# A change to a kernel

A Trainium2 kernel in raw Bass. Each change is traced through the code before it is run; then its result is given, and at the end why.

## The inputs

From the reference program:

~~~python
D_MODEL = 1024
BATCH = 1
SEQ = 512
DEPTH = 1
GLA_HEADS = 4
GLA_DK = 128
GLA_DV = 256
GLA_GATE_RANK = 16
GLA_TAU = 16.0
GLA_CHUNK = 64
NSA_HEADS = 8
NSA_GROUPS = 2
NSA_REP = NSA_HEADS // NSA_GROUPS
NSA_DH = 64
NSA_CMP_LEN = 32
NSA_CMP_STRIDE = 16
NSA_SLC_LEN = 64
NSA_N_SEL = 16
NSA_WINDOW = 512
NSA_Q_BLOCK = 128
D_FF = 2816
RMS_EPS = 1e-6
NEG = -1e30
GLA_QK_W = GLA_HEADS * GLA_DK
GLA_V_W = GLA_HEADS * GLA_DV
NSA_Q_W = NSA_HEADS * NSA_DH
NSA_KV_W = NSA_GROUPS * NSA_DH
NSA_GATE_W = NSA_HEADS * 3
IN_SPLITS = (GLA_QK_W, GLA_QK_W, GLA_V_W, GLA_V_W, GLA_GATE_RANK,
             NSA_Q_W, NSA_KV_W, NSA_KV_W, NSA_KV_W, NSA_KV_W, NSA_KV_W, NSA_KV_W,
             NSA_GATE_W, D_MODEL, D_MODEL)
IN_WIDTH = 4 * GLA_QK_W // 2 + 2 * GLA_V_W + GLA_GATE_RANK + NSA_Q_W + 6 * NSA_KV_W + NSA_GATE_W + 2 * D_MODEL
CHUNK = 64
MIX_WIDTH = D_MODEL
CONV_A_WIDTH = D_MODEL // 4
CONV_A_K = 3
CONV_B_WIDTH = D_MODEL // 4
CONV_B_K = 31
SB_HEAD_DIM = 64
def setup_inputs(seed=0):
    out = dict(first_inputs(seed))
    for name, value in second_inputs(seed + 1).items():
        if name != "x":
            out[name + "_2"] = value
    return out
def setup_inputs(seed=0):
    import zlib
    import numpy as np
    out = dict(_drawn_inputs(seed))
    spreads = {}
    factors = {'nsa_cmp_pe_k': 8.0,
     'g_attn_2': 4.689,
     'b_conv_b_2': 64.0,
     'ln_b_g_2': 64.0,
     'ln_b_b_2': 64.0,
     'g_ffn_2': 24.55,
     'g_final_2': 8.075}
    for name, (base, spread) in spreads.items():
        noise = np.random.default_rng([zlib.crc32(name.encode()), seed]).standard_normal(out[name].shape)
        drawn = base * np.exp(spread * noise) if base else spread * noise
        out[name] = jnp.asarray(drawn.astype(out[name].dtype))
    for name, factor in factors.items():
        out[name] = (out[name] * factor).astype(out[name].dtype)
    return out
~~~

## The kernel

This version passes the check below. Parts that the changes do not touch are left out, as marked.

~~~python
from collections import defaultdict
from contextlib import ExitStack
import numpy as np
import concourse.bass as bass
from concourse import mybir
F32 = mybir.dt.float32
F32R = mybir.dt.float32r
U32 = mybir.dt.uint32
ALU = mybir.AluOpType
ACT = mybir.ActivationFunctionType
AXX = mybir.AxisListType.X
P = 128
S = 512
D = 1024
TT = S // P
KD = D // P
RMS_EPS = 1e-6
LN_EPS = 1e-5
NEG = -1e30
GLA_H, DK, DV, RANK, TAU, CHUNK = 4, 128, 256, 16, 16.0, 64
NCH = S // CHUNK
NH, NG, DH = 8, 2, 64
REP = NH // NG
CL, CS = 32, 16
NCMP = (S - CL) // CS + 1
D_FF, D_FF2 = 2816, 4096
CW, KA, KB = 256, 3, 31
SLOPES = 2.0 ** (-8.0 * (np.arange(NH) + 1) / NH)
SBH = 8
FILLS = [(1, 3, 6), (1, 4), (1, 4), (0, 2, 4)]
SCALED_BY_ACT = (3,)
PACE = 2
AHEAD = 4
PIECES = (2, 4, 3, 2)
FILL2_STEPS = (0, 3, 6, 9, 12, 15, 20, 24, 30, 36, 37)
_w = dict(gq=512, gk=512, gv=1024, gr=1024, ga=16, nq=512, kc=128, vc=128, ks=128, vs=128, kw=128,
          vw=128, gate=24, mg=1024, mn=1024)
OFF1 = dict(zip(_w, np.cumsum([0] + list(_w.values()))[:-1].tolist()))
_w2 = dict(ab=256, ac=256, ah=256, glu=512, q=512, k=512, v=512)
OFF2 = dict(zip(_w2, np.cumsum([0] + list(_w2.values()))[:-1].tolist()))
CH = 1024
def cols(start, n):
    return list(range(start, start + n))
def groups_of(n, sizes):
    out, at = [], 0
    for s in sizes:
        out.append((at, s))
        at += s
# ... lines 49 to 55 stand in the diff
    def by_column(layer, w, c, nk=KD):
        here = CH // nk
        for a in range(0, len(c), here):
            out[layer].append((layer, w, 0, nk, c[a:a + here]))
    def by_row(layer, w, c, row0, nk):
        here = CH // len(c)
        for a in range(0, nk, here):
            out[layer].append((layer, w, row0 + a * P, min(here, nk - a), c))
    o = OFF1
    for n in range(2):
        by_row("gla v", "w_in", cols(o["gv"] + 512 * n, 512), 0, KD)
    for h in range(GLA_H):
        by_column("gla qk", "w_in", cols(o["gq"] + DK * h, DK) + cols(o["gk"] + DK * h, DK))
    by_row("nsa v gates", "w_in", cols(o["vs"], P) + cols(o["vw"], P) + cols(o["gate"], 24) + cols(o["ga"], RANK), 0, KD)
    by_column("nsa kc vc", "w_in", cols(o["kc"], P) + cols(o["vc"], P))
    by_column("gla r", "w_in", cols(o["gr"], D))
    by_column("nsa ks kw", "w_in", cols(o["ks"], P) + cols(o["kw"], P))
    for j in range(REP):
        by_column("nsa q", "w_in", cols(o["nq"] + DH * j, DH) + cols(o["nq"] + DH * (REP + j), DH))
    by_column("merge gates", "w_in", cols(o["mg"], D) + cols(o["mn"], D))
    by_column("proj gla", "w_proj_gla", cols(0, D))
    by_column("proj nsa", "w_proj_nsa", cols(0, D), 4)
    for n in range(2):
        by_row("out", "w_out", cols(512 * n, 512), 0, KD)
    for f in range(D_FF // P):
        by_column("up 1", "w_ffn_gate", cols(P * f, P))
        by_column("up 1", "w_ffn_up", cols(P * f, P))
    for t0, nt in FFN1_GROUPS:
        for n in range(2):
            by_row("down 1", "w_ffn_down", cols(512 * n, 512), P * t0, nt)
    o = OFF2
    by_column("glu 2", "w_in_2", cols(o["glu"], 512))
    by_row("v 2", "w_in_2", cols(o["v"], 512), 0, KD)
    for f in range(4):
        by_column("qk 2", "w_in_2", cols(o["q"] + P * f, P) + cols(o["k"] + P * f, P))
    by_column("ac ah 2", "w_in_2", cols(o["ac"], 512))
    by_column("ab 2", "w_in_2", cols(o["ab"], 256))
    for n in range(2):
        by_row("out 2", "w_out_2", cols(512 * n, 512), 0, KD)
    by_column("up 2", "w_ff1_2", cols(0, D_FF2))
    for t0, nt in FFN2_GROUPS:
        for n in range(2):
            by_row("down 2", "w_ff2_2", cols(512 * n, 512), P * t0, nt)
    return out
CHUNKS = []
def plan():
    return CHUNKS
_vec = [("norm_mix_pre", 8), ("norm_ffn_pre", 8), ("g_attn_2", 8), ("g_ffn_2", 8), ("gla_b_alpha", 4),
        ("gla_norm_g", 2), ("b_conv_b_2", 2), ("ln_b_g_2", 2), ("ln_b_b_2", 2)]
VEC, NVEC = {}, 0
for _name, _n in _vec:
    VEC[_name] = (NVEC, _n)
    NVEC += _n
_con = [("ident", P), ("eps", 2), ("gla_mask", P), ("upper", P), ("block", P), ("before", P), ("ones", P),
        ("dist", S), ("cmp_dist", TT * NCMP), ("cmp_mask", TT * 32),
        ("q_scale", REP), ("slopes", NH), ("minus_slopes", NH)]
CON, NCON = {}, 0
for _name, _n in _con:
    CON[_name] = (NCON, _n)
    NCON += _n
def constants():
    p, c = np.arange(P)[:, None], np.arange(P)[None, :]
    out = np.zeros((P, NCON), np.float32)
    def put(name, a):
        o, n = CON[name]
        out[:, o:o + n] = np.broadcast_to(a, (P, n))
    put("ident", p == c)
    put("gla_mask", (p <= c) & (p // CHUNK == c // CHUNK))
    put("upper", -1.0 * (p >= c))
    put("block", np.where(p < c, 0.0, NEG))
    put("before", p < c)
    put("ones", 1.0)
    put("eps", np.array([RMS_EPS, LN_EPS]))
    key = np.arange(S)[None, :] - (S - P)
    put("dist", np.where(key <= p, key - p, NEG))
    t = p + P * np.arange(TT)[None, :]
    end = CS * np.arange(NCMP) + CL - 1
    seen = end[None, None, :] <= t[:, :, None]
    put("cmp_dist", np.where(seen, end[None, None, :] - t[:, :, None], NEG).reshape(P, -1))
    m = np.zeros((P, TT, 32))
# ... lines 136 to 150 left out
o_squared o_sumsq o_rs o_normed r_sig og_made gate_exp gate_d load_w1k load_w1v load_pek load_pev load_w2k load_w2v
# ... lines 152 to 167 left out
    def place(self, name, at, shape, dt=F32):
# ... lines 169 to 285 left out
def rstd_index(stage, i, which=1):
# ... lines 287 to 293 left out
class Order:
# ... lines 295 to 299 left out
    def wait_ge(self, name, value):
        if self.covered.get(name, 0) < value:
            self.covered[name] = value
            self.queue.wait_ge(self.k.sem[name], value)
# ... lines 304 to 309 left out
    def bring(self, most):
        end = min(len(CHUNKS), self.split + most)
        while self.split < end:
            n = self.split
            if n in GUESTS:
                if GUESTS[n][0] not in self.guests:
                    return
            elif n in BEFORE and BEFORE[n] not in self.freed:
                return
            self.split += 1
            self.split_chunk(n, SIZES[n], self.freed.get(BEFORE.get(n)))
# ... lines 321 to 325 left out
    def by_column(self, layer, evacuate, n_tiles, src="h", nk=KD, width=P, f0=0):
        f = 0
        while f < n_tiles:
            n = self.next_chunk(layer)
            here = len(CHUNKS[n][4]) // width
            for w in range(here):
# ... lines 332 to 335 left out
                if w == here - 1:
                    self.freed[n] = t
                self.bring(PACE)
# ... lines 339 to 347 left out
    def second_halves(self, stage):
        self.turn(stage, TT - 1)
        self.h_from = ("norm", stage)
        for evacuate, f, n in self.held:
# ... lines 352 to 356 left out
            self.bring(PACE)
    def by_row(self, layer, evacuate, nk, src="h", halves=(0, 1), tile_by_tile=False, tag=(), late=(), begun=0):
# ... lines 359 to 362 left out
        for n, i in order:
# ... lines 364 to 381 left out
            for n, i, (t, *_) in first:
# ... lines 383 to 387 left out
                self.bring(PACE)
# ... lines 389 to 397 left out
    def run(self):
# ... lines 399 to 407 left out
        self.ffn(1, FFN1_GROUPS, self.up1, self.down1_out)
# ... lines 409 to 437 left out
    def rows_phase(self):
# ... lines 439 to 442 left out
        self.bring(NRAW)
        self.turn(0, 1)
        self.bring(1)
        self.h_from = ("norm", 0)
        for i in range(TT):
            if i + 2 < TT:
                self.x0_scaled(i + 2)
            next(tiles)
# ... lines 451 to 456 left out
    def gla_phase(self):
# ... lines 458 to 466 left out
        for n, _ in enumerate(self.by_row("gla v", self.gv_out, KD, halves=(1,))):
            if n < 3:
                next(front)
        finish(front)
        for h in range(GLA_H):
            front = self.gla_front(h + 1) if h + 1 < GLA_H else iter(())
            if h == GLA_H - 1:
                self.load_w1_k()
            for n, _ in enumerate(self.gla_head(h)):
                next(rest if n in FILLS[h] else front, None)
            finish(front)
        finish(rest)
    def compression_phase(self):
        self.compression_begin()
        def late_fills():
            yield from self.by_column("gla r", self.gr_out, 2, f0=KD - 2)
            yield from self.by_column("nsa q", self.nq_out, REP)
        late = late_fills()
        for x in range(2):
            self.cmp_windows(x)
        for x in range(2):
            next(late)
            if x:
                self.cmp_project(0)
            self.cmp_hidden(x)
            self.cmp_silu(x)
        next(late)
        self.cmp_project(1)
        finish(late)
    def piece_tile(self, layer, evacuate, f, src):
        n, t = self.next_chunk(layer), self.t
        self.t += 1
        for j in range(KD):
            self.column_piece(t, (evacuate.__name__, f), n, j, src)
            if j == 1 and self.open_gate:
                self.gate_log(*self.open_gate)
            if j == 3 and self.open_gate:
                self.gate_inverse(*self.open_gate)
                self.open_gate = None
            if j in (2, 5):
                self.bring(1)
            if j == KD - 1:
                evacuate(f, t)
                self.freed[n] = t
            yield
    def merge_pieces(self):
        for f in range(KD):
            self.og_split(f)
            yield from self.piece_tile("merge gates", self.mg_out, f, "h")
            self.open_gate = "mg", f
        for f in range(KD):
            yield from self.piece_tile("proj gla", self.pg_out, f, "og")
            if f == KD - 1:
                self.freed["og"] = self.t - 1
            yield from self.piece_tile("merge gates", self.mn_out, f, "h")
            self.open_gate = "mn", f
        self.gate_log(*self.open_gate)
        self.gate_inverse(*self.open_gate)
    def nsa_phase(self):
        self.nsa_begin()
        pieces = self.merge_pieces()
        def fill(n):
            for _ in range(n):
                next(pieces, None)
        def values(u, scores):
            i, b = KEY_UNITS[u]
            self.key_turn(u, 0)
            next(scores, None)
            fill(PIECES[2])
            for kb in range(i + 1):
                if kb < i:
                    self.key_turn(u, kb + 1)
                if kb:
                    fill(PIECES[3])
                self.key_value(u, kb)
                next(scores, None)
            if b == 1:
                self.nsa_out(i)
        def scores(u):
            for j in range(REP):
                self.key_score(u, j)
                if j:
                    self.key_prob(u, j - 1)
# ... lines 550 to 564 stand in the diff
                values(u - 1, here)
            if b == 0:
                self.cmp_turn(i)
                next(here, None)
                fill(PIECES[2])
                self.cmp_value(i)
            finish(here)
        self.key_weigh(len(KEY_UNITS) - 1)
        fill(PIECES[1])
        values(len(KEY_UNITS) - 1, iter(()))
        finish(pieces)
    def merge_phase(self):
        self.wide_linear()
        free_at = self.t
        for f, _ in enumerate(self.by_column("proj nsa", self.pn_out, KD, src="on", nk=4)):
            self.mixed_split(f, free_at)
        self.h_from = ("mixed",)
    def up1(self, g, t0, nt):
        for j in range(2 * t0 if g else AHEAD, 2 * (t0 + nt)):
            yield from self.by_column("up 1", self.up_out if j % 2 else self.gate_out, 1, f0=j // 2)
    def up2(self, g, t0, nt):
        done = 0 if g else AHEAD
        yield from self.by_column("up 2", self.ff_out, nt - done, f0=t0 + done)
    def ffn(self, layer, groups, up, down_out):
        self.ffn_begin(layer)
        if layer == 1:
            first = [(self.up_out if j % 2 else self.gate_out, j // 2) for j in range(AHEAD)]
        else:
            first = [(self.ff_out, f) for f in range(AHEAD)]
        finish(self.first_halves(f"up {layer}", 2 * layer - 1, first))
        self.second_halves(2 * layer - 1)
        for g in range(len(groups) + 1):
            if g < len(groups):
                finish(up(g, *groups[g]))
            else:
                self.last_up = self.t
                self.exp_ln_tables()
            if g:
                t0, nt = groups[g - 1]
                last = g == len(groups)
                rows = self.by_row(f"down {layer}", down_out, nt, src=("f", layer, t0, g - 1), tile_by_tile=last,
                                   tag=(g - 1,), late=(2, 3) if last and layer == 1 else ())
                for n, _ in enumerate(rows):
                    if last and layer == 1 and n in (5, 6):
                        self.turn(2, n - 5)
    def softplus(self, h):
        for n in range(len(SB_UNITS)):
            self.sb_scores(h, n)
            yield
            self.sb_logs(h, n)
            yield
    def stick(self, h):
        for n in range(len(SB_UNITS)):
            self.sb_sums(h, n)
            yield
            if n:
                self.sb_values(h, n - 1)
                yield
        self.sb_values(h, len(SB_UNITS) - 1)
        if h % 2:
            self.sb_out(h)
            self.cats_made.append(4 + h // 2)
        yield
    def second_mixers(self):
        self.second_begin()
        self.cats_made = []
        def conv_b():
            for f in range(2):
                for j in range(KB):
                    self.conv_b_tap(f, j)
                    yield
        def norm_b():
            for step in range(5):
                self.norm_b_step(step)
                if step == 4:
                    self.cats_made += [2, 3]
                    self.exp_ln_tables()
                yield
        on_vector, norm = conv_b(), norm_b()
        glu = self.first_halves("glu 2", 2, [(self.glu_out, f) for f in range(4)])
        rows = self.by_row("v 2", self.v2_out, KD, halves=(0,))
        self.down1_late(2)
        next(glu)
        next(glu)
# ... lines 649 to 654 stand in the diff
        self.second_halves(2)
        for _ in rows:
            for _ in range(6):
                next(on_vector, None)
        tiles_qk = self.by_column("qk 2", self.qk2_out, 8)
        for _ in range(4):
            next(tiles_qk)
            for _ in range(3):
                next(on_vector, None)
        def rest():
            for _ in range(2):
                yield next(tiles_qk)
            yield from self.by_column("ac ah 2", self.ac_out, 2)
            yield from self.by_column("ac ah 2", self.ah_out, 2)
            for _ in range(2):
                yield next(tiles_qk)
            for f in range(2):
                for j in range(KA):
                    self.conv_a_tap(f, j)
            yield from self.by_column("ab 2", self.ab_out, 2)
        self.one_linear_bank()
        fills2 = rest()
        finish(self.softplus(0))
        unsplit = list(range(KD))
        free_at = None
        def split_cat():
            for f in [f for f in unsplit if f in self.cats_made]:
                unsplit.remove(f)
                self.cat_order.append(f)
                self.cat_split(f, len(self.cat_order), free_at)
                yield
        step = 0
        for h in range(SBH):
            ahead = self.softplus(h + 1) if h + 1 < SBH else iter(())
            for _ in self.stick(h):
                next(ahead, None)
                if step in FILL2_STEPS:
                    if next(fills2, "done") == "done":
                        free_at = self.t
                elif free_at is not None:
                    next(split_cat(), None)
                step += 1
                for _ in range(2):
                    if next(on_vector, "done") == "done" and step % 2:
                        next(norm, None)
                        break
            finish(ahead)
        finish(fills2, on_vector, norm)
        free_at = self.t
        self.wide_linear()
        finish(split_cat())
        self.h_from = ("cat",)
    def nothing(self, *_):
        pass
    setup = first_load = a_turn = x0_squares = residual = scale = turn = split_chunk = nothing
    column_tile = column_half = column_piece = row_tile = gate_log = gate_inverse = nothing
    gla_begin = gla_gate_in = gla_gate_sum = gla_gate_exp = gla_attn = gla_kd = gla_update = gla_state = nothing
    gla_out = gla_norm = load_w1_k = compression_begin = cmp_windows = cmp_hidden = cmp_silu = cmp_project = nothing
    nsa_begin = cmp_score = cmp_softmax = cmp_turn = cmp_value = key_score = key_prob = key_weigh = nothing
    key_turn = key_value = nsa_out = og_split = mixed_split = out_begin = ffn_begin = exp_ln_tables = nothing
    second_begin = conv_a_tap = conv_b_tap = norm_b_step = one_linear_bank = wide_linear = nothing
    sb_scores = sb_logs = sb_sums = sb_values = sb_out = cat_split = final_gain = end = nothing
    def gv_out(self, n, i, t): pass
    def qk_out(self, f, t): pass
    def nv_out(self, n, i, t): pass
    def cv_out(self, f, t): pass
    def gr_out(self, f, t): pass
    def nk_out(self, f, t): pass
    def nq_out(self, f, t): pass
    def mg_out(self, f, t): pass
    def mn_out(self, f, t): pass
    def pg_out(self, f, t): pass
    def pn_out(self, f, t): pass
    def ow_out(self, n, i, t):
        if n == 1:
            self.turn_behind(1, i, t)
    def gate_out(self, f, t): pass
    def up_out(self, f, t): pass
    def ff_out(self, f, t): pass
    def down1_out(self, g, n, i, t):
        if n == 1 and g == len(FFN1_GROUPS) - 1:
            self.residual(2, i, t)
            self.scale(2, i, t)
    def down1_late(self, i):
        for n in range(2):
            self.down1_out(len(FFN1_GROUPS) - 1, n, i, self.tile("down1_out", len(FFN1_GROUPS) - 1, n, i))
# ... lines 741 to 751 left out
class Listing(Order):
# ... lines 753 to 758 left out
    def bring(self, most):
        pass
# ... lines 761 to 769 left out
def place_chunks():
# ... lines 771 to 773 left out
    for n in REGULAR:
        s = next(s for s in turns if s not in OG_SLOTS or n > last_og)
# ... lines 776 to 805 left out
class SyncProgram(Order):
# ... lines 807 to 842 left out
    def compression_begin(self):
        k = self.k
        self.wait_ge("o_normed", 2 * GLA_H)
        self.wait_ge("og_made", KD - 2)
# ... lines 847 to 875 left out
class TensorProgram(Order):
# ... lines 877 to 906 left out
    def input_ready(self, src, j, i=TT - 1):
# ... lines 908 to 918 left out
        else:
            _, layer, t0, _ = src
            self.wait_ge("f_lo_made", (layer - 1) * (D_FF // P) + t0 + j + 1)
# ... lines 922 to 1123 left out
                                  k.nsa_k[rows, b, 0:P * (i + 1)], start=True, stop=True).then_inc(k.sem["key_raw"], 1)
# ... lines 1125 to 1210 left out
class ScalarProgram(Order):
# ... lines 1212 to 1319 left out
    def gr_out(self, f, t):
        self.wait_ge("og_made", KD - 2 if f == KD - 2 else f - 1 if f > 1 else 0)
# ... lines 1322 to 1357 left out
    def f_high(self, f, g, groups, down):
        k = self.k
        at = f - groups[g][0] - (D_FF // P if down == "down2_out" else 0)
# ... lines 1361 to 1363 left out
    def up_out(self, f, t):
        g = group_of(FFN1_GROUPS, f)
        self.wait_ge("lin_dve", self.k.dve_count[t])
        self.f_high(f, g, FFN1_GROUPS, "down1_out")
    def ff_out(self, f, t):
        k = self.k
        g = group_of(FFN2_GROUPS, f)
        at = D_FF // P + f
# ... lines 1372 to 1376 left out
    def down1_out(self, g, n, i, t):
        if g == len(FFN1_GROUPS) - 1:
# ... lines 1379 to 1486 left out
    def og_split(self, f):
        k = self.k
        self.wait_ge("og_made", f + 1)
# ... lines 1490 to 1554 left out
class VectorProgram(Order):
# ... lines 1556 to 1575 left out
    def residual(self, stage, i, t):
# ... lines 1577 to 1587 left out
        for n in range(2):
            a, x = k.acc[:, i, HALVES[n]], k.x1[:, i, HALVES[n]]
            here = t - 1 + n
            of = self.bank("tile", here)[:, :] if stage == 1 else a
            made, done = ("lin_dve", k.dve_count[here]) if stage == 1 else ("resid", residual_count(2, i, n) - 1)
# ... lines 1593 to 1683 left out
                                                ALU.mult).then_inc(k.sem["o_normed"], 1)
# ... lines 1685 to 1716 left out
    def up_out(self, f, t):
        k = self.k
        g = group_of(FFN1_GROUPS, f)
# ... lines 1720 to 1723 left out
        self.f_low(f, g, FFN1_GROUPS[g][0])
    def ff_out(self, f, t):
        k = self.k
        g = group_of(FFN2_GROUPS, f)
        at = D_FF // P + f
# ... lines 1729 to 1731 left out
        self.f_low(at, g, D_FF // P + FFN2_GROUPS[g][0])
# ... lines 1733 to 1778 left out
        x = k.x1[:, i, HALVES[n]]
        self.wait_ge("lin_done", t + 1)
        self.tt(x, x, self.bank("tile", t)[:, :], ALU.add).then_inc(k.sem["lin_dve"], 1)
        super().ow2_out(n, i, t)
    def cmp_windows(self, x):
        k = self.k
        self.wait_ge("o_normed", 2 * GLA_H)
        self.wait_ge("load_pev" if x else "load_pek", 16)
        self.wait_ge("lin_act", self.by_act("cv_out", x))
        for half in range(2):
            blocks = k.kc_vc[:, x, :].rearrange("p (n l) -> p l n", l=CS)[:, :, half:half + NCMP]
            own = slice(CS * half, CS * half + CS)
            self.tt(k.windows[:, x, own, :], blocks, k.pe_t[:, x, own].unsqueeze(2).broadcast_to([P, CS, NCMP]),
                    ALU.add).then_inc(k.sem["win_made"], 1)
    def cmp_silu(self, x):
        k = self.k
        a, b, c = (k.hid[:, n, 0:NCMP] for n in range(3))
        self.wait_ge("hid_exp", x + 1)
        self.nc.vector.tensor_scalar(b, a, 1.0, None, ALU.add).then_inc(k.sem["hid_made"], 1)
        self.wait_ge("hid_made", 3 * x + 1)
        self.nc.vector.reciprocal(b, b).then_inc(k.sem["hid_made"], 1)
        self.wait_ge("hid_made", 3 * x + 2)
        self.tt(c, self.bank("hid", x)[:, 0:NCMP], b, ALU.mult).then_inc(k.sem["hid_made"], 1)
    def cmp_project(self, x):
        k = self.k
        bank = self.bank("cmp", x)
        self.wait_ge("cmp_kv", x + 1)
        if x == 0:
            self.nc.vector.tensor_copy(k.kc_t[:, 0:NCMP], bank[:, 0:NCMP]).then_inc(k.sem["kc_made"], 1)
            return
        self.wait_ge("v4_zero", 1)
        for r in range(REP):
            self.nc.vector.tensor_copy(k.v4[32 * r:32 * r + NCMP, :, DH * r:DH * r + DH],
                                       bank[32 * r:32 * r + NCMP, 0:P].rearrange("p (g d) -> p g d", g=NG)).then_inc(
                k.sem["v4_made"], 1)
    def cmp_score(self, i):
        k = self.k
        c = QUERY_TILES.index(i)
        distance = k.C("cmp_dist").rearrange("p (i n) -> p i n", n=NCMP)[:, i, :]
        self.wait_ge("pc_zero", 1)
        self.wait_ge("pc_turned", c)
        for g in range(NG):
            self.wait_ge("cmp_raw", 2 * c + g + 1)
            raw = self.bank("cmp_score", i, g)[:, 0:REP * NCMP].rearrange("p (h n) -> p h n", n=NCMP)
            self.tt(k.pc[:, REP * g:REP * (g + 1), 0:NCMP], raw, distance.unsqueeze(1).broadcast_to([P, REP, NCMP]),
                    ALU.add).then_inc(k.sem["cmp_dve"], 1)
    def cmp_softmax(self, i):
        k = self.k
        c = QUERY_TILES.index(i)
        made = k.sem["cmp_dve"]
        p = k.pc[:, :, 0:NCMP]
        mx, sm, wt = (k.sc[:, n, 32:40] for n in range(3))
        seen = k.C("cmp_mask").rearrange("p (i n) -> p i n", n=32)[:, i, 0:NCMP]
        def over_keys(a):
            return a.unsqueeze(2).broadcast_to([P, NH, NCMP])
        self.wait_ge("cmp_dve", 10 * c + 2)
        self.nc.vector.tensor_reduce(mx, p, AXX, ALU.max).then_inc(made, 1)
        self.wait_ge("cmp_dve", 10 * c + 3)
        self.tt(p, p, over_keys(mx), ALU.subtract).then_inc(made, 1)
        self.wait_ge("cmp_dve", 10 * c + 4)
        self.tt(p, p, over_keys(k.C("slopes")), ALU.mult).then_inc(made, 1)
        self.wait_ge("cmp_exp", c + 1)
        self.nc.vector.tensor_reduce(sm, p, AXX, ALU.add).then_inc(made, 1)
        self.wait_ge("cmp_dve", 10 * c + 6)
        self.nc.vector.reciprocal(wt, sm).then_inc(made, 1)
        self.wait_ge("cmp_dve", 10 * c + 7)
        self.wait_ge("gate_d", 2 * i + 2)
        self.tt(wt, wt, k.nsa_g[:, :, :].rearrange("p i (h b) -> p i h b", b=3)[:, i, :, 0], ALU.mult).then_inc(made, 1)
        self.wait_ge("cmp_dve", 10 * c + 8)
        self.tt(p, p, over_keys(wt), ALU.mult).then_inc(made, 1)
        self.wait_ge("cmp_dve", 10 * c + 9)
        self.tt(p, p, seen.unsqueeze(1).broadcast_to([P, NH, NCMP]), ALU.mult).then_inc(made, 1)
    def cmp_turn(self, i):
        k = self.k
        c = QUERY_TILES.index(i)
        self.wait_ge("pc_turned", c + 1)
        self.wait_ge("cmp_o", c)
        self.nc.vector.tensor_copy(k.pc_t[:, :, :].rearrange("p g q -> p (g q)"), self.bank("pc", i)[:, 0:2 * P]).then_inc(
            k.sem["pc_t_made"], 1)
    def key_score(self, u, j):
# ... lines 1859 to 1864 stand in the diff
            c = 8 * (u % 2) + REP * g + j
            self.wait_ge("key_raw", NH * u + NG * j + g + 1)
            self.nc.vector.tensor_tensor_reduce(probs_of(k, u, REP * g + j), self.bank("score", u, j, g)[:, 0:width],
                                                k.C("dist")[:, S - width:S], -float(SLOPES[REP * g + j]), 3e38, ALU.add,
                                                ALU.min, k.sc[:, 0, c:c + 1]).then_inc(k.sem["key_max"], 1)
    def key_weigh(self, u):
        k = self.k
        i, b = KEY_UNITS[u]
        c0 = 8 * (u % 2)
        sm, wt = k.sc[:, 1, c0:c0 + NH], k.sc[:, 2, c0:c0 + NH]
        gates = k.nsa_g[:, :, :].rearrange("p i (h b) -> p i h b", b=3)[:, i, :, 1 + b]
        self.wait_ge("key_exp", NH * u + NH)
        self.nc.vector.reciprocal(wt, sm).then_inc(k.sem["key_w"], 1)
        self.wait_ge("key_w", 2 * u + 1)
        self.wait_ge("gate_d", 2 * i + 2)
        self.tt(wt, wt, gates, ALU.mult).then_inc(k.sem["key_w"], 1)
        self.wait_ge("key_w", 2 * u + 2)
        for head in range(NH):
            if head % REP not in SCALED_BY_ACT:
                p = probs_of(k, u, head)
                self.nc.vector.tensor_scalar(p, p, wt[:, head:head + 1], None, ALU.mult).then_inc(
                    k.sem["p_scaled_dve"], 1)
    def key_turn(self, u, kb):
        k = self.k
        at = KEY_BEFORE[u] + kb
        self.wait_ge("p_turned", NG * at + 2)
        if at > 1:
            self.wait_ge("pv_done", NG * (at - 1))
        self.nc.vector.tensor_copy(k.turned_at[1][at % 2], self.bank("turned", at, 1)[:, :]).then_inc(k.sem["pt_dve"], 1)
    def nsa_out(self, i):
        k = self.k
        c = QUERY_TILES.index(i)
        o = self.bank("nsa_o", i)[:, :].rearrange("p (f q) -> p f q", f=REP)
        at = (slice(None), slice(None), slice(P * i, P * i + P))
        self.wait_ge("on_hi_made", c + 1)
        self.tt(k.on_lo[at], o, k.on_hi[at].bitcast(F32), ALU.subtract).then_inc(k.sem["on_lo_made"], 1)
    def og_split(self, f):
        k = self.k
        if f % 2:
            self.wait_ge("og_hi_made", f + 1)
            hi, lo = k.og_of(f)
            self.tt(lo, k.o_gla[:, f, :], hi.bitcast(F32), ALU.subtract).then_inc(k.sem["og_lo_dve"], 1)
    def mixed_split(self, f, t):
        k = self.k
        if f not in MIXED_BY_POOL:
            self.wait_ge("mx_hi", f + 1)
            self.tt(k.h_lo[:, f, :], k.mix_gates[:, f, :], k.h_hi[:, f, :].bitcast(F32), ALU.subtract).then_inc(
                k.sem["mx_lo_dve"], 1)
    def conv_a_tap(self, f, j):
        k = self.k
        out, source, w = k.cat[:, f, :], k.ua[:, f, j:j + S], k.wa[:, f, j:j + 1]
        if j == 0:
            self.wait_ge("zero_ua", 1)
            self.wait_ge("load_wa", 16)
            self.wait_ge("lin_dve", self.by_dve("ah_out", f))
            self.nc.vector.tensor_scalar(out, source, w, None, ALU.mult).then_inc(k.sem["conv_a"], 1)
        else:
            self.wait_ge("conv_a", KA * f + j)
            self.nc.vector.scalar_tensor_tensor(out, source, w, out, ALU.mult, ALU.add).then_inc(k.sem["conv_a"], 1)
    def conv_b_tap(self, f, j):
        k = self.k
        out, source, w = k.cat[:, 2 + f, :], k.gb[:, f, j:j + S], k.wb[:, f, j:j + 1]
        if j == 0:
            self.wait_ge("zero_gb", 1)
            self.wait_ge("load_wb", 16)
            self.wait_ge("glu_made", f + 1)
            self.nc.vector.tensor_scalar(out, source, w, k.V("b_conv_b_2", f), ALU.mult, ALU.add).then_inc(
                k.sem["conv_b"], 1)
        else:
            self.wait_ge("conv_b", KB * f + j)
            self.nc.vector.scalar_tensor_tensor(out, source, w, out, ALU.mult, ALU.add).then_inc(k.sem["conv_b"], 1)
    def norm_b_step(self, step):
        k = self.k
        c = [k.cat[:, 2 + f, :] for f in range(2)]
        if step == 0:
            self.wait_ge("nb_pe", 1)
            for f in range(2):
                self.nc.vector.scalar_tensor_tensor(c[f], self.bank("norm_b", 0)[:, :], -1.0 / CW, c[f], ALU.mult,
                                                    ALU.add).then_inc(k.sem["nb_dve"], 1)
        if step == 3:
# ... lines 1945 to 1956 left out
        before = SP_HEAD * h + SP_BEFORE[n]
# ... lines 1958 to 1975 left out
class PoolProgram(Order):
# ... lines 1977 to 1990 left out
    def gr_out(self, f, t):
# ... lines 1992 to 1995 left out
        self.nc.gpsimd.tensor_tensor(k.o_gla[:, f, :], k.o_gla[:, f, :], r, ALU.mult).then_inc(k.sem["og_made"], 1)
    def compression_begin(self):
        k = self.k
        self.wait_ge("og_made", KD - 2)
# ... lines 2000 to 2017 left out
    def second_begin(self):
        k = self.k
        self.wait_ge("lin_dve", self.by_dve("down1_out", len(FFN1_GROUPS) - 1, 1, TT - 1))
        self.nc.gpsimd.memset(k.ua[:, :, 0:KA - 1], 0.0).then_inc(k.sem["zero_ua"], 1)
        self.nc.gpsimd.memset(k.gb[:, :, 0:KB - 1], 0.0).then_inc(k.sem["zero_gb"], 1)
def group_of(groups, f):
    return next(g for g, (t0, nt) in enumerate(groups) if t0 <= f < t0 + nt)
# ... lines 2025 to 2089 left out
~~~

## The check

Each version is built for the chip and then run in the instruction-level simulator with its race detector on. The run must end, and the outputs must be finite and agree with the reference within bounds. A version can fail by a data race, a semaphore race, a deadlock, NaN or inf, wrong values, a read of memory that it has not written, or a refusal by the build. The simulator fills memory that was never written with NaN and refuses most reads of bytes that still belong to an earlier tile. The race detector takes semaphore waits and drains, with what follows from them, as order. Queue order serves between TensorE's matmuls and transposes, except in the row-tile case below; on another engine it does not order a compute instruction's write after an earlier compute instruction's read, whatever the distance. It also counts as data races, when nothing orders them, two engines on one PSUM bank and 32-partition quadrant, reads included; two matmuls from different row tiles of one tiling mode into one bank and quadrant; and two Pool instructions in which different Q7 cores both read or both write the same 16 partitions, the cores being counted from each operand's start partition. A wait on an engine's compute instruction covers its earlier compute instructions. Most reads of SBUF or PSUM bytes last written under another tensor's name are refused, padding included.

## Change 1, to the kernel above

~~~diff
--- before.py
+++ after.py
@@ -49,7 +49,7 @@
     assert at == n
     return out
 NSA_ROWS = sum((cols(DH * j, DH) + cols(DH * (REP + j), DH) for j in range(REP)), [])
-FFN1_GROUPS = groups_of(D_FF // P, [6, 6, 6, 4])
+FFN1_GROUPS = groups_of(D_FF // P, [6, 6, 4, 6])
 FFN2_GROUPS = groups_of(D_FF2 // P, [6, 6, 5, 5, 5, 5])
 def catalogue():
     out = defaultdict(list)
@@ -550,15 +550,15 @@
                 yield
             self.key_prob(u, REP - 1)
         for u, (i, b) in enumerate(KEY_UNITS):
+            here = scores(u)
+            next(here)
             if u:
                 self.key_weigh(u - 1)
+            fill(PIECES[0])
             if b == 0:
                 self.cmp_score(i)
                 fill(PIECES[0])
                 self.cmp_softmax(i)
-            here = scores(u)
-            next(here)
-            fill(PIECES[0])
             next(here)
             fill(PIECES[1])
             if u:
@@ -649,6 +649,7 @@
         self.turn(2, 2)
         self.down1_late(3)
         finish(glu)
+        self.bring(PACE)
         self.h_from = ("norm", 2)
         next(rows)
         next(rows)
@@ -1859,6 +1860,7 @@
         k = self.k
         i, b = KEY_UNITS[u]
         width = P * (i + 1)
+        self.wait_ge("og_made", KD)
         if u > 1:
             self.wait_ge("p_turned", NG * KEY_BEFORE[u - 1])
         for g in range(NG):
~~~

### Trace

1. Hunks in order.
   - `FFN1_GROUPS` goes from sizes 6, 6, 6, 4 to 6, 6, 4, 6. This touches the "down 1" chunk list, the f slots, and the waits built from `t0`.
   - `nsa_phase`: `here = scores(u)`, the first `next(here)` and one `fill(PIECES[0])` move ahead of `cmp_score`. `next(here)` also moves ahead of `key_weigh(u - 1)`. This touches the score banks, `probs_of`, `k.sc` and `k.pc`.
   - `second_mixers`: one more `self.bring(PACE)` after `finish(glu)`. This touches chunk slots and split order.
   - Vector `key_score`: a new `wait_ge("og_made", KD)`.

2. Group coverage. 6+6+4+6 = 22 = `D_FF // P`, so `assert at == n` holds. Starts are 0, 6, 12, 16. `by_row` with 512 columns takes `CH // 512` = 2 rows per chunk, so chunks per half are 3, 3, 2, 3, against 3, 3, 3, 2 before. Both give 22 chunks over two halves, so the catalogue length does not move.

3. Does a last group of 6 overflow an f slot? The index is `at = f - groups[g][0]`, at most 5, as in groups 0 and 1. `up1` for g = 3 runs j from 32 to 43, f = 16 to 21. For g = 2 it runs j = 24 to 31, f = 12 to 15. Tensor waits for `f_lo_made` at `t0 + j + 1`, last 16+5+1 = 22, which is the number of f tiles. `group_of` and `FFN1_GROUPS[g][0]` follow the list. The f slot's reuse wait is in left-out lines, but `f_high` receives the groups as an argument.

4. The last group is `tile_by_tile`, so its chunks of both halves may be live together: 6 instead of 4. "down 2" ends with size 5, which also makes 3 chunks per half, 6 in all, and it too is run `tile_by_tile`. There are still 8 row tiles, so `n in (5, 6)` still calls `turn(2, 0)` and `turn(2, 1)`. Slot placement is computed in `place_chunks`, partly left out; the turnover around glu cannot be fully formed.

5. Could a second-phase buffer overwrite f slots 4 and 5, now read by the last group? Pool `second_begin` waits for `by_dve("down1_out", len(FFN1_GROUPS) - 1, 1, TT - 1)`, the last evacuation of the last group, which follows all its matmuls. That closes its memsets.

6. The extra `bring(PACE)`. It splits at most two more chunks. `bring` returns when `BEFORE[n] not in self.freed` or a guest window is not open, and hands `split_chunk` the freeing tile. A freed tile has already been issued in the shared order, so for its slot an earlier split waits on earlier matmuls. No cycle follows from that wait. It also offsets chunks freed later by step 4.

7. Vector order for u >= 1 is now `key_score(u, 0)`, then `key_weigh(u - 1)`. Does the score need the weighing? It writes `probs_of(k, u, ...)` and `k.sc[:, 0, c]` with c from `8 * (u % 2)`. The weighing uses rows 1 and 2 of the other parity and the probabilities of u-1. For u = 2, score columns are 0 and 4 in row 0; the weighing of u = 1 uses 8:16. Disjoint, provided `probs_of` alternates as the wait below implies.

8. Reuse after two units: `wait_ge("p_turned", NG * KEY_BEFORE[u - 1])` covers turns of all units up to u-2. Those turns were issued in `values(u - 2)`, in iteration u-1, before the moved `next(here)`. Turning follows scaling and exponentials, so the old readers are covered and no wait points forward. `key_weigh(u - 1)` needs `key_exp` NH*u, produced by `key_prob(u - 1, 3)` in the previous `finish(here)`.

9. At u = 0, `key_score` formerly followed `cmp_score`, whose `wait_ge("pc_zero", 1)` was a Pool wait and could order the score after earlier Pool work, `gr_out` included. That cover is gone ahead of the first score. Does anything replace it? `wait_ge("og_made", KD)` does for Pool's `o_gla` work: each Pool `gr_out` adds 1, f = 0 to 7, giving 8 = KD. The last two come from `late_fills`, finished before `nsa_phase`. Nothing visible in those needs a key score, so the wait is met. Where the probabilities are placed is left out.

10. Compressed scores. `cmp_score` still waits for `cmp_raw` 2c+g+1 and `pc_turned` c; `cmp_softmax` counts `cmp_dve` only among the steps of `cmp_score` and its own. Its scratch is columns 32:40 of `k.sc`, away from 0:16. `key_score` does not increment `cmp_dve`, so counts hold. Fills for b == 0 remain two of `PIECES[0]`, and one for b == 1, so tile numbering is kept. Whether a "cmp_score" bank aliases a "score" bank, with a wait built on the old order, is in left-out Tensor lines.

11. Weighing. No printed line shows a broken count, a cycle or an unordered access. Remaining risks are bank sharing of step 10 and slot pacing of step 4. The riskiest new access is the early write of `probs_of(k, 0, ...)`, closed as far as printed by `wait_ge("og_made", KD)`. The forecast is a pass.

Verdict before the run: it passes the check (chance of passing: 73 in 100).

### Result

The version passed the check. It also gave the right result on a Trainium2 chip.

## Why change 1 passed

A near version failed with a data race:

~~~text
RaceCondition: Single-core race (core 0)
WRITE(probs_92) without proper synchronization with prior op READ(rr_late_84) which is Pool instruction #23, but this WRITE is only synchronized with Pool instructions through #22.
Prior Instruction I-12307 :  PL TensorTensor wait:S[o_normed]>=8 out=[dt.float32@o_gla_63_set+3072:[[4096, 128], [1, 512]]] in=[dt.float32@o_gla_63_set+3072:[[4096, 128], [1, 512]], dt.float32@rr_late_84_set:[[1024, 128], [1, 512]]] op=AluOpType.mult  update:S[og_made]++1
[cut]
~~~

From that version to this one:

~~~diff
--- before.py
+++ after.py
@@ -650,4 +650,5 @@
         self.down1_late(3)
         finish(glu)
+        self.bring(PACE)
         self.h_from = ("norm", 2)
         next(rows)
@@ -1860,4 +1861,5 @@
         i, b = KEY_UNITS[u]
         width = P * (i + 1)
+        self.wait_ge("og_made", KD)
         if u > 1:
             self.wait_ge("p_turned", NG * KEY_BEFORE[u - 1])
~~~

The easiest place to break was the first score. The change puts `next(here)` ahead of `cmp_score` and `cmp_softmax`, so at u = 0 `key_score` writes `probs_of(k, u, REP * g + j)` without Vector having passed their waits.

The near version lacked the new wait. Its message names a write of `probs_92` against the read of `rr_late_84` by Pool instruction #23, I-12307, a multiply that increments `og_made`. That is Pool `gr_out`. Its `o_gla` operand starts at element 3072, which is 6 tiles of 512, and its other input is the first half of `rr_late`, so it is the f = 6 multiply. The writer is likely the first `key_score`; the message does not print it.

`self.wait_ge("og_made", KD)` closes this. Pool `gr_out` adds 1 for each f from 0 to 7, so 8 is reached only when the last multiply has completed, and the f = 6 one comes before it. The code supplies the count, and the check's text says that a wait on an engine's compute instruction covers its earlier compute instructions. `compression_phase` emits the last two multiplies through `late`, before `nsa_phase`, so the wait looks forward to nothing visible.

The old order had cover through the waits of the moved calls. Which wait carried it is not settled: the producer of `pc_zero` and part of the Pool code are left out. The other differing line, `self.bring(PACE)`, comes later in the program and no message ties it to this race.

The trace in hindsight. The forecast was right. Step 9 decided it: it saw that the first score lost its cover against Pool's `gr_out` and closed that with `og_made` at 8. One detail of step 8 is wrong without harm: `key_prob(u - 1, 3)` does not always come in `finish(here)`, since the `next(scores, None)` calls in `values` can exhaust the generator earlier; it still precedes `key_weigh(u - 1)`. Step 9 offered `pc_zero` only as something that "could order" the score after `gr_out`. That stays a guess, since its producer is not printed, and so does the placement of the probabilities over `rr_late`, which only the message reveals. The pass settles for the simulator the doubts left open in steps 3, 4 and 10: reuse of the f slots, chunk slots with 6 chunks in the last group, and bank sharing between the compressed and key scores. Steps 7 and 8 rested on `probs_of` alternating, which is left out. The chip gave the right result separately.

To carry over. When a write is moved ahead of calls that held waits, check which other engine's last read of the reused bytes those waits covered, and that a wait with the full count, here `og_made` at `KD`, now stands before the write.
